# A change to a kernel

A Trainium2 kernel in raw Bass. Each change is traced through the code before it is run; then its result is given, and at the end why.

## The inputs

From the reference program:

~~~python
D_MODEL = 1024
BATCH = 1
SEQ = 512
DEPTH = 1
D_BRANCH = 512
N_BRANCHES = 3
EPS = 1e-6
GMLP_CHUNK = 128
GMLP_GROUPS = 4
GMLP_GDIM = D_BRANCH // GMLP_GROUPS
GLA_HEADS = 4
GLA_DK = D_BRANCH // 2 // GLA_HEADS
GLA_DV = D_BRANCH // GLA_HEADS
GLA_GATE_RANK = 16
GLA_GATE_TAU = 16.0
GLA_CHUNK = 64
DSA_HEADS = 4
DSA_HDIM = D_BRANCH // DSA_HEADS
DSA_IDX_HEADS = 4
DSA_IDX_DIM = 64
DSA_QBLOCK = 128
DSA_TOPK_MAX = 256
N_BUCKETS = 32
MAX_DISTANCE = 128
N_GROUPS = 4
EXPERTS_PER_GROUP = 4
N_EXPERTS = N_GROUPS * EXPERTS_PER_GROUP
D_EXPERT = 256
TOPK_IN_GROUP = 2
IN_SIZES = (
    D_BRANCH, D_BRANCH,
    GLA_HEADS * GLA_DK, GLA_HEADS * GLA_DK,
    GLA_HEADS * GLA_DV, GLA_HEADS * GLA_DV,
    GLA_GATE_RANK,
    DSA_HEADS * DSA_HDIM, DSA_HEADS * DSA_HDIM, DSA_HEADS * DSA_HDIM,
    DSA_IDX_HEADS * DSA_IDX_DIM, DSA_IDX_DIM, DSA_IDX_HEADS,
    N_BRANCHES * D_MODEL,
)
N_IN = sum(IN_SIZES)
N_META = 16
BLOCK_Q = 128
META_PAD = BLOCK_Q - N_META
def setup_inputs(seed=0):
    out = dict(first_inputs(seed))
    for name, value in second_inputs(seed + 1).items():
        if name != "x":
            out[name + "_2"] = value
    return out
def setup_inputs(seed=0):
    import zlib
    import numpy as np
    out = dict(_drawn_inputs(seed))
    spreads = {}
    factors = {'gmlp_ln_g': 4.503,
     'gmlp_ln_b': 22.964,
     'gmlp_b_s': 2.959,
     'gla_b_gate': 6.052,
     'gla_norm_g': 3.163,
     'dsa_qnorm_g': 8.0,
     'dsa_knorm_g': 8.0,
     'b_branch_gate': 4.775,
     'b_group': 51.369,
     'b_router': 44.499,
     'b_forget_2': 4.888,
     'g_ffn2_post_2': 3.684,
     'rel_bias': 4.629}
    for name, (base, spread) in spreads.items():
        noise = np.random.default_rng([zlib.crc32(name.encode()), seed]).standard_normal(out[name].shape)
        drawn = base * np.exp(spread * noise) if base else spread * noise
        out[name] = __import__('jax').numpy.asarray(drawn.astype(out[name].dtype))
    for name, factor in factors.items():
        out[name] = (out[name] * factor).astype(out[name].dtype)
    return out
~~~

## The kernel

This version passes the check below. Parts that the changes do not touch are left out, as marked.

~~~python
from contextlib import ExitStack
import numpy as np
import concourse.bass as bass
from concourse import mybir
F32 = mybir.dt.float32
F32R = mybir.dt.float32r
ALU = mybir.AluOpType
ACT = mybir.ActivationFunctionType
AX = mybir.AxisListType.X
P = 128
D = 1024
SQ_OWN = 3
KT = D // P
SEQ = 512
META = 16
TALL = SEQ + META
# ... lines 17 to 20 left out
RING = 3
CH = 2048
SLOTS = 4
TOPK = 128
# ... lines 25 to 33 left out
CHUNK = 64
SUB = 16
D_FF = 2816
FF_UNITS = D_FF // 256
# ... lines 38 to 59 left out
        self.eng, self.ready, self.free = eng, ready, free
        self.g = 0
        self.more = 0
    def claim(self):
        if self.g >= SLOTS:
            self.eng.wait_ge(self.free[self.g % SLOTS], self.g // SLOTS + self.more)
        return self.g % SLOTS
    def made(self, ins):
        ins.then_inc(self.ready[self.g % SLOTS], 1)
        self.g += 1
    def arrive(self):
        self.eng.wait_ge(self.ready[self.g % SLOTS], self.g // SLOTS + 1 + self.more)
        return self.g % SLOTS
    def release(self, ins):
        ins.then_inc(self.free[self.g % SLOTS], 1)
        self.g += 1
    def skip(self, n=1):
        self.g += n
    def wait_released(self, g):
        self.eng.wait_ge(self.free[g % SLOTS], g // SLOTS + 1 + self.more)
# ... lines 80 to 83 left out
        self.eng, self.sem, self.n, self.more = eng, sem, 0, 0
    def mark(self, ins):
        self.n += 1
        ins.then_inc(self.sem, 1)
        return self.n
    def wait(self, n=None):
        self.eng.wait_ge(self.sem, (self.n if n is None else n) + self.more)
# ... lines 91 to 97 left out
def build(nc, a, one_hot, out):
    with ExitStack() as ctx:
        BASE = 1280
        names = {}
        def at(name, off, shape, dt=F32):
            names[name] = off
            return nc.alloc_sbuf_tensor_at(name, [P] + list(shape), dt, offset=off)
        def sem(name):
            return ctx.enter_context(nc.semaphore(name))
        PS = ctx.enter_context(nc.psum_tensor("PS", [P, SLOTS, 2, 512], F32))
        B = BASE
        w_raw = at("w_raw", B, [RING, CH])
        w_lo = at("w_lo", B, [RING, CH], F32R); B += RING * CH * 4
        w_hi = at("w_hi", B, [RING, CH], F32R); B += RING * CH * 4
        R = at("R", B, [KT, TALL]); B += KT * TALL * 4
        HF_OFF = B
        Hf = at("Hf", B, [KT, TALL]); B += KT * TALL * 4
        HH_AT = B
        HH = at("HH", B, [KT, TALL], F32R); B += KT * TALL * 4
        HL_AT = B
        HL = at("HL", B, [KT, TALL], F32R); B += KT * TALL * 4
# ... lines 119 to 151 left out
        def ar(name, off, shape, dt=F32):
            assert off + int(np.prod(shape)) * 4 <= room, (name, off, room)
            return at(name, A0 + off, shape, dt)
        def hf(name, off, shape, dt=F32):
            assert off + int(np.prod(shape)) * 4 <= 3 * KT * TALL * 4
            return at(name, HF_OFF + off, shape, dt)
# ... lines 158 to 219 left out
        mod_late = ar("mod_late", 86016, [2, KT, 256])
# ... lines 221 to 228 stand in the diff
        permT = ar("permT", 40960, [NTOK, SEQ], F32R)
        ysort = ar("ysort", 0, [NTOK, D])
        XSH = hf("XSH", 0, [NTOK, KT, P], F32R)
        XSL = hf("XSL", 16384, [NTOK, KT, P], F32R)
# ... lines 233 to 250 left out
        for x, off in enumerate([BASE + 16384 * q for q in range(3)] + [A0 + 81920, A0 + 49152, A0 + 16384]):
# ... lines 252 to 278 left out
        free = [sem(f"psum_free{s}") for s in range(SLOTS)]
        w_in_sem = [sem(f"chunk_landed{s}") for s in range(RING)]
        hi_done = sem("chunk_hi_done")
        split = sem("chunk_split")
# ... lines 283 to 306 left out
        hraw_ready = sem("h_ready")
        hh_ready = sem("h_hi_ready")
        hl_ready = sem("h_lo_ready")
        act_link = sem("act_link")
        dve_link = sem("dve_link")
# ... lines 312 to 335 left out
        yh_ready = sem("y_hi_ready")
# ... lines 337 to 342 stand in the diff
        tmh_ready = sem("h2_rows_hi_ready")
# ... lines 344 to 376 left out
        n_p1, n_m1, n_wo = len(P1), 18, 4
        n_ff, n_p2, n_m2 = 3 * FF_UNITS, 12, 12
# ... lines 379 to 381 left out
        KQV = [c0 for _, c0 in P2[:6]]
        FORGET_AT, FOX_FROM = 1, 3
        FOX = [(m, i) for m in range(4) for i in range(NTOK)]
# ... lines 385 to 390 stand in the diff
            if n < MOD1:
# ... lines 392 to 394 left out
        def _(sp):
            count = [0, 0]
            def load(src, shape_k, n, more=0):
                c = count[0]
                if c >= RING:
                    sp.wait_ge(begun, c - RING + 2 + more)
                dst = w_raw[:, c % RING, :].rearrange("p (k n) -> p k n", k=shape_k)
                sp.dma_start(dst, src).then_inc(w_in_sem[c % RING], 16)
# ... lines 403 to 405 left out
            def load_mod(n):
# ... lines 407 to 410 left out
                dst, landed, _ = mod_slot(n)
                sp.dma_start(dst, wk("w_mod")[:, :, 256 * n:256 * n + 256]).then_inc(landed, 16)
# ... lines 413 to 463 left out
            def swiglu_loads(gate, up, down, units):
                load(gate(0), KT, 256)
                load(up(0), KT, 256)
                c0 = count[0]
# ... lines 468 to 529 left out
        def _(pool):
# ... lines 531 to 542 left out
            pool.affine_select(out=tri[:, :], in_=ones[:, :], compare_op=ALU.is_ge, fill=0.0, base=0,
                               pattern=[[1, P]], channel_multiplier=-1).then_inc(consts, 1)
            pool.affine_select(out=outside[:, :], in_=outside[:, :], compare_op=ALU.is_ge, fill=OUTSIDE, base=0,
                               pattern=[[-1, P]], channel_multiplier=1).then_inc(consts, 1)
# ... lines 547 to 552 stand in the diff
            for c in range(1, RING):
                split_chunk(c, c)
            rounds = (BEFORE_MOE - RING) // RING
            assert RING * (rounds + 1) == BEFORE_MOE
            with pool.Fori(0, rounds) as i:
                for s in range(RING):
                    split_chunk(RING + s, s, i)
            pool.wait_ge(area_free, 1)
            pool.iota(iota[:, :], pattern=[[1, SEQ]], base=0, channel_multiplier=0,
# ... lines 562 to 573 stand in the diff
            mm = nc.tensor.matmul
            cur = {"c": 0, "more": 0}
            def begin_chunk():
                c = cur["c"]
                pe.wait_ge(split, c + 1 + cur["more"])
                cur["c"] += 1
                cur["fresh"] = True
                return c % RING
            def product(o, l, r, **k):
                ins = mm(o, l, r, **k)
                if cur["fresh"]:
                    ins.then_inc(begun, 1)
                    cur["fresh"] = False
                return ins
# ... lines 588 to 594 left out
            def fm_chunk(nk, mt, rh, rl_, T, after=None):
                s_w = begin_chunk()
                hi = w_hi[:, s_w, :].rearrange("p (k n) -> p k n", k=nk)
                lo = w_lo[:, s_w, :].rearrange("p (k n) -> p k n", k=nk)
                for m in range(mt):
                    s = W.claim()
                    for k in range(nk):
                        cs = slice(P * m, P * m + P)
                        if cur["h"] is not None and m == 0:
                            pe.wait_ge(hl_ready, cur["h"] + k + 1)
                        ins = three(outs_of(s, T), (hi[:, k, cs], lo[:, k, cs]), (rh(k), rl_(k)), k == 0, k == nk - 1)
                    W.made(ins)
                    if after is not None:
                        after(m)
                cur["h"] = None
            def h_operands(t0_, T):
                return (lambda k: HH[:, k, t0_:t0_ + T]), (lambda k: HL[:, k, t0_:t0_ + T])
            def tm_chunk(tiles, after=None):
                s_w = begin_chunk()
                hi = w_hi[:, s_w, :].rearrange("p (k n) -> p k n", k=KT)
                lo = w_lo[:, s_w, :].rearrange("p (k n) -> p k n", k=KT)
                for t, (t_0, tn) in enumerate(tiles):
                    s = W.claim()
                    for k in range(KT):
                        for n, (l, r) in enumerate(((HH, hi), (HH, lo), (HL, hi))):
                            ins = product(PS[0:tn, s, 0, 0:256], l[:, k, t_0:t_0 + tn], r[:, k, :],
                                          start=k == 0 and n == 0, stop=k == KT - 1 and n == 2)
# ... lines 622 to 627 stand in the diff
                G, J = token_groups(T)
# ... lines 629 to 634 left out
            def sum_squares(T, sq, last=KT - 1):
                G, J = token_groups(T)
                s = W.claim()
                for k in range(last + 1):
                    if k == last and last < KT - 1:
                        hcount["sum"] += 1
                        pe.wait_ge(sqsum_ready, hcount["sum"])
                    else:
                        pe.wait_ge(sq_ready, hcount["sq"] + k + 1)
# ... lines 644 to 648 left out
            def spread_root(T):
                hcount["rs"] += 1
                pe.wait_ge(rs_ready, hcount["rs"])
                spread_rms(0, T)
            def norm(T):
                sum_squares(T, Hf, SQ_OWN)
                spread_root(T)
            def await_h(now=True):
                if now:
                    pe.wait_ge(hl_ready, hcount["hl"] + KT)
                else:
                    cur["h"] = hcount["hl"]
                hcount["hl"] += KT
# ... lines 662 to 1016 left out
            def gate_up_half(u, half):
# ... lines 1018 to 1027 left out
                hi = m_hi[x][:, :].rearrange("p (g k f) -> p g k f", g=2, k=4)
                lo = m_lo[x][:, :].rearrange("p (g k f) -> p g k f", g=2, k=4)
# ... lines 1030 to 1042 left out
            def down(u):
                x = chunk_c(u) % M_SLOTS
                blk, ee = u // N_GRP, u % N_GRP
                pe.wait_ge(m_landed[x], 32 * (chunk_c(u) // M_SLOTS + 1))
                pe.wait_ge(at_ready, u + 1)
                if ee == 0 and blk >= 2:
                    pe.wait_ge(y_added, blk - 1)
                w = m_raw[x][:, :].rearrange("p (k n) -> p k n", k=2)
                for k in range(2):
                    for b in range(2):
                        ins = mm(PS[:, 2 + blk % 2, b, :], m_aT[:, k, :], w[:, k, 512 * b:512 * b + 512],
                                 start=ee == 0 and k == 0, stop=ee == N_GRP - 1 and k == 1)
                ins.then_inc(m_used, 1)
# ... lines 1056 to 1066 left out
            for m in range(KT):
                s = W.claim()
                for j in range(NTOK):
                    for n, ys in enumerate((YSH[:, j, :], YSL[j][:, :])):
                        ins = mm(PS[:, s, 0, :], ys[:, P * m:P * m + P], permT[:, j, :],
# ... lines 1072 to 1105 stand in the diff
            tok5 = [(META + P * t, P) for t in range(NTOK)] + [(0, META)]
            full, real = h_operands(0, TALL), h_operands(META, SEQ)
            def fox_logits(m, i):
# ... lines 1109 to 1131 left out
                last = []
                for e in range(2):
                    for cs in cols:
                        c0 = max(cs.start, d0)
# ... lines 1136 to 1141 left out
            def fox_transposes(x):
                m, i = FOX[x]
                pe.wait_ge(pn2_ready, x + 1)
                for part in range(1 if i < NTOK - 1 else 2):
                    s = W.claim()
                    for e in range(2) if i < NTOK - 1 else (part,):
                        src = pr2[:, x % 3, e, :]
# ... lines 1149 to 1151 left out
                        b, c0 = (e, P * (i + 1)) if i < NTOK - 1 else (1, 0)
# ... lines 1153 to 1185 left out
            for n_p, (kind, c0) in enumerate(P2):
# ... lines 1187 to 1202 left out
                else:
                    fm_chunk(KT, 2, *full, TALL, after)
            while at_step["n"] < len(FOX) + 4:
                fox_step()
            merge(2, YH2, YL2, META)
# ... lines 1208 to 1215 stand in the diff
                for half in range(2):
# ... lines 1217 to 1221 left out
            assert cur["c"] == NCHUNK
        @block.scalar
        def _(act):
# ... lines 1225 to 1231 stand in the diff
                return ap if T <= 512 else ap.rearrange("p (b n) -> p b n", b=2)
            def evac(out_, func=ACT.Copy, src=None, **k):
# ... lines 1234 to 1239 left out
            def norm(T, src, shift=None, split=True, tiles=True):
                for k in range(KT):
                    if tiles:
                        W.wait_released(W.g - KT + k)
                    else:
                        n_["r"] += 1
                        act.wait_ge(r_ready, n_["r"])
# ... lines 1247 to 1254 stand in the diff
                        n_["hraw"] += 1
                        act.wait_ge(hraw_ready, n_["hraw"])
# ... lines 1257 to 1260 left out
                    af(HH[:, k, 0:T], Hf[:, k, 0:T], ACT.Copy).then_inc(hh_ready, 1)
            hi = {"c": 0, "rounds": 0}
            def next_hi():
                c = hi["c"]
# ... lines 1265 to 1274 stand in the diff
            for t in range(NTOK):
                L.mark(af(sq_scratch[:, t, :], x_tok[:, t, :], ACT.Square, accum_out=ssq[:, t:t + 1]))
            L.wait()
            af(rsc[:, 0:NTOK], ssq[:, :], ACT.Sqrt, scale=1.0 / D, bias=eps[:, 0:1]).then_inc(root_ready, 1)
            act.wait_ge(cols_ready, 1)
            af(c_act[:, :], C1[:, V1["c"]:V1["c"] + KT], ACT.Silu).then_inc(cact_ready, 1)
            real = lambda k: R[:, k, META:TALL]
            every = lambda k: R[:, k, 0:TALL]
# ... lines 1283 to 1292 left out
            for k in range(KT):
                h, gain, shift = Hf[:, k, 0:SEQ], gain1[:, k:k + 1], modc[:, k:k + 1]
                if k % 2:
                    L(af(h, h, ACT.Identity, bias=shift, scale=gain))
                    af(HH[:, k, 0:SEQ], h, ACT.Copy).then_inc(hh_ready, 1)
                else:
                    af(HH[:, k, 0:SEQ], h, ACT.Identity, bias=shift, scale=gain).then_inc(hh_ready, 1)
# ... lines 1300 to 1302 left out
            af(w_small_hi[:, :, :], w_small[:, :, :], ACT.Copy).then_inc(small_hi, 1)
# ... lines 1304 to 1324 left out
            def gla_out(h):
                evac(og[:, h, :].rearrange("p (c b t) -> p b c t", b=2, t=CHUNK),
                     src=lambda s: PS[:, s, :, 0:SEQ // 2].rearrange("p b (c t) -> p b c t", t=CHUNK))
# ... lines 1328 to 1564 left out
            for t in range(NTOK):
# ... lines 1566 to 1569 left out
                af(TMH[:, t, :, :].rearrange("p k (m a) -> p m a k", a=16),
                   PS[:, s, :, :].rearrange("p b (m a k) -> p (b m) a k", a=16, k=KT), ACT.Copy).then_inc(tmh_ready, 1)
# ... lines 1572 to 1574 left out
            for k in range(KT):
# ... lines 1576 to 1579 left out
                act.sem_inc(xs_hi, 1)
# ... lines 1581 to 1586 left out
            def block_hi(blk):
                j = act.value_load(sched[0:1, 0, blk:blk + 1], min_val=0, max_val=NTOK - 1)
                af(XBH[:, blk % 2, :, :].rearrange("p k n -> p (k n)"),
                   XSH[:, bass.ds(j, 1), :, :].rearrange("p j k n -> p (j k n)"), ACT.Copy).then_inc(xb_hi, 1)
# ... lines 1591 to 1594 left out
            def silu_of(u):
                act.wait_ge(m_used, chunk_b(u) + 1)
                af(m_sg[:, :], PS[:, 0, u % 2, 0:256], ACT.Silu).then_inc(sg_ready, 1)
            def act_rows(u):
# ... lines 1599 to 1601 left out
                af(m_aT[:, :, :].rearrange("p k n -> p (k n)"), PS[:, 1, u % 2, 0:256], ACT.Copy).then_inc(at_ready, 1)
# ... lines 1603 to 1606 left out
            for n in range(UNITS):
# ... lines 1608 to 1616 left out
                if n % N_GRP == 0 and n // N_GRP >= N_GRP:
                    sorted_y = n // N_GRP - N_GRP
                    act.wait_ge(y_added, sorted_y + N_GRP)
                    af(YSH[:, sorted_y, :], ysort[:, sorted_y, :], ACT.Copy).then_inc(ysh_ready, 1)
            act.wait_ge(y_added, BLOCKS)
            af(YSH[:, NTOK - 1, :], ysort[:, NTOK - 1, :], ACT.Copy).then_inc(ysh_ready, 1)
# ... lines 1623 to 1659 stand in the diff
            def forget():
# ... lines 1661 to 1667 left out
            def fox_exp(x):
# ... lines 1669 to 1671 left out
                for e in range(2):
                    if e == 0 or i == NTOK - 1:
                        s = W.arrive()
                    src = PS[:, s, e, 0:n_all] if i < NTOK - 1 else PS[:, s, :, :].rearrange("p b n -> p (b n)")[:, 0:n_all]
# ... lines 1676 to 1741 left out
            for _ in range(4):
# ... lines 1743 to 1750 stand in the diff
                    s = W.arrive()
                    ins = af(o_tok[:, t, 512 * half:512 * half + 512], ps(s), ACT.Copy)
                    W.release(ins)
                    W.wait_released(W.g - 1)
                    act.sem_inc(o_ready, 1)
        @block.vector
        def _(dve):
            W = PsumWalk(dve, ready, free)
# ... lines 1759 to 1765 stand in the diff
                return ap if T <= 512 else ap.rearrange("p (b n) -> p b n", b=2)
            def h_lo(T):
                for k in range(KT):
# ... lines 1769 to 1774 stand in the diff
                    dve.wait_ge(sq_ready, n_["sq"] + k + 1)
                    ins = tt(total, total, sq[:, k, 0:T], ALU.add)
# ... lines 1777 to 1781 left out
            def norm(T, src, gain, post=None, split=True):
                G, J = token_groups(T)
                add_squares(Hf, T)
                W.wait_released(W.g)
                W.skip()
                v_.reciprocal(rsc[0:G, 0:J], rsc[0:G, 0:J]).then_inc(rs_ready, 1)
                apply_rms(T, src, gain, post, split)
            def apply_rms(T, src, gain, post=None, split=True):
                s = W.arrive()
                for k in range(KT):
# ... lines 1792 to 1794 left out
                    elif post is None:
                        ins.then_inc(hraw_ready, 1)
                    else:
                        L.mark(ins)
                if post is not None:
                    L.wait()
                    W.wait_released(W.g - 1)
                    for k in range(KT):
# ... lines 1803 to 1808 stand in the diff
                n = n_["mod"]
                n_["mod"] += 1
# ... lines 1811 to 1819 left out
                stt(o, raw[:, KT - 1, :], c_act[:, KT - 1:KT], o, ALU.mult, ALU.add).then_inc(macc_ready, 1)
                if n >= MOD1:
                    dve.wait_ge(macc_ready, d + 1)
                    dve.sem_inc(mod_used, 1)
# ... lines 1824 to 1832 left out
            dve.sem_inc(cols_ready, 1)
# ... lines 1834 to 1848 left out
            def mod_sum(n):
                d = mod_dve(n)
                dve.wait_ge(mod_scaled, n - 1)
                v_.tensor_reduce(macc[:, d % 2, :].unsqueeze(2), mod_early[n][:, :, :].rearrange("p k n -> p n k"), AX, ALU.add).then_inc(
# ... lines 1853 to 1879 left out
            def scores(x0):
                for x in range(x0, x0 + 4):
# ... lines 1882 to 1885 left out
                    src = relu_s[:, x % 2, 0:w]
# ... lines 1887 to 1891 left out
            rounds = [(i, r) for i in (1, 2, 3) for r in range(TOPK // 8)]
# ... lines 1893 to 1960 left out
            HEADS = [(dq, eps[:, 2:3]), (dk, C1[:, kn:kn + 1]), (og, C1[:, gn:gn + 1])]
# ... lines 1962 to 2338 left out
            blocks = []
# ... lines 2340 to 2347 left out
            L.wait()
# ... lines 2349 to 2361 left out
            def add_block(blk):
                dve.wait_ge(m_used, chunk_c(N_GRP * blk + N_GRP - 1) + 1)
                y = ysort[:, bass.ds(blocks[blk], 1), :].rearrange("p j n -> p (j n)")
                tt(y, y, PS[:, 2 + blk % 2, :, :].rearrange("p b n -> p (b n)"), ALU.add).then_inc(y_added, 1)
            def sorted_lo(j):
                dve.wait_ge(ysh_ready, j + 1)
                tt(YSL[j][:, :], ysort[:, j, :], YSH[:, j, :].bitcast(F32), ALU.subtract).then_inc(ysl_ready, 1)
# ... lines 2369 to 2387 left out
            sorted_lo(NTOK - 1)
# ... lines 2389 to 2435 stand in the diff
            def c2(n):
                return lambda k: C2[:, 8 * n + k:8 * n + k + 1]
            L.mark(ts(gain1[:, :], C2[:, 8:16], 0.5, None, ALU.mult))
            L.mark(ts(gain2[:, :], C2[:, 40:48], 0.5, None, ALU.mult))
# ... lines 2440 to 2447 stand in the diff
            L.mark(ts(selF[:, :], ones[:, 0:8], 0.0, None, ALU.mult))
            L.mark(v_.tensor_copy(identR[:, :], ident[:, :]))
            L.mark(v_.tensor_copy(outR[:, :], outside[:, :]))
            L.wait()
            for b in range(4):
                L.mark(v_.tensor_copy(selF[32 * b:32 * b + 8, :], ident[32 * b:32 * b + 8, 32 * b:32 * b + 8]))
            L.wait()
            def forget_sums():
# ... lines 2456 to 2464 left out
                dve.sem_inc(negF_ready, 1)
# ... lines 2466 to 2547 left out
            merge([ya2[:, k, :] for k in range(4)] + [pc[:, k, META:TALL] for k in range(4)], YH2, YL2, sg2, mt2, 2)
# ... lines 2549 to 2559 stand in the diff
_INS = ["x", "c", "w_mod", "b_mod", "g_norm1", "g_norm2", "w_in", "gmlp_ln_g", "gmlp_ln_b", "gmlp_w_s", "gmlp_b_s",
# ... lines 2561 to 2582 left out
~~~

## The check

Each version is built for the chip and then run in the instruction-level simulator with its race detector on. The run must end, and the outputs must be finite and agree with the reference within bounds. A version can fail by a data race, a semaphore race, a deadlock, NaN or inf, wrong values, a read of memory that it has not written, or a refusal by the build. The simulator fills memory that was never written with NaN and refuses most reads of bytes that still belong to an earlier tile. The race detector takes semaphore waits and drains, with what follows from them, as order. Queue order serves between TensorE's matmuls and transposes, except in the row-tile case below; on another engine it does not order a compute instruction's write after an earlier compute instruction's read, whatever the distance. It also counts as data races, when nothing orders them, two engines on one PSUM bank and 32-partition quadrant, reads included; two matmuls from different row tiles of one tiling mode into one bank and quadrant; and two Pool instructions in which different Q7 cores both read or both write the same 16 partitions, the cores being counted from each operand's start partition. A wait on an engine's compute instruction covers its earlier compute instructions. Most reads of SBUF or PSUM bytes last written under another tensor's name are refused, padding included.

## Change 1, to the kernel above

~~~diff
--- before.py
+++ after.py
@@ -221,8 +221,20 @@
         yacc = ar("yacc", 0, [KT, TALL])
         ah = ar("ah", 16896, [2, 2, TALL], F32R)
         al = ar("al", 25344, [2, 2, TALL], F32R)
-        actf = ar("actf", 33792, [2, TALL])
-        sg = ar("sg", 38016, [2, TALL])
+        sg = hf("sg", 0, [2, TALL])
+        actf = hf("actf", 4224, [2, TALL])
+        fu = hf("fu", 8448, [TALL // 2])
+        fx = hf("fx", 9504, [TALL // 2])
+        fp = hf("fp", 10560, [TALL // 2])
+        HHx = ar("HHx", 33792, [3, 4, TALL // 2], F32R)
+        HLx = ar("HLx", 46464, [3, 4, TALL // 2], F32R)
+        HXr = ar("HXr", 46464, [3, 4, TALL // 2])
+        HLr = at("HLr", HL_AT, [KT, TALL])
+        wx_raw, wx_lo, wx_hi = [], [], []
+        for x, off in enumerate((77824, 90112, 65536)):
+            wx_raw.append(ar(f"wx_raw{x}", off, [3, 4, P]))
+            wx_lo.append(ar(f"wx_lo{x}", off, [3, 4, P], F32R))
+            wx_hi.append(ar(f"wx_hi{x}", off + 6144, [3, 4, P], F32R))
         TMH = ar("TMH", 0, [NTOK, KT, P], F32R)
         TML = ar("TML", 16384, [NTOK, KT, P], F32R)
         perm = ar("perm", 32768, [NTOK, SEQ], F32R)
@@ -337,6 +349,18 @@
         yl_ready = sem("y_lo_ready")
         merged_ready = sem("merged_ready")
         moe_act = sem("swiglu_act_ready")
+        wn_ready = sem("chunk_block_sum_in_place_ready")
+        wx_ready = sem("chunk_extra_blocks_ready")
+        hix_done = sem("chunk_extra_hi_done")
+        splitx = sem("chunk_extra_split")
+        hp_ready = sem("h_block_lo_by_pool_ready")
+        t_ready = sem("h_block_sums_ready")
+        t3_ready = sem("h_block_difference_ready")
+        fp_ready = sem("first_block_product_copied")
+        gate_sum = sem("gate_blocks_summed")
+        gate_silu = sem("gate_silu_done")
+        actf_ready = sem("swiglu_product_ready")
+        ah_ready = sem("swiglu_product_hi_ready")
         area_free = sem("projection_tiles_taken")
         h2_ready = sem("h2_tile_ready")
         iota_ready = sem("iota_ready")
@@ -385,6 +409,18 @@
         NCHUNK = n_p1 + n_m1 + n_wo + n_ff + n_p2 + n_m2 + n_wo + n_ff
         BEFORE_MOE = n_p1 + n_m1 + n_wo
         block = ctx.enter_context(nc.Block())
+        FF_AT = (BEFORE_MOE, BEFORE_MOE + n_ff + n_p2 + n_m2 + n_wo)
+        HH_AT_FF = (2 * KT, 4 * KT + 12)
+        def seven(c):
+            for b in FF_AT:
+                if 0 <= c - b < n_ff - 1:
+                    return c - b < 2 or (c - b - 2) % 3 < 2
+            return False
+        def seven_made(c):
+            return sum(seven(x) for x in range(c))
+        def weight_blocks(w):
+            w = w.rearrange("p (k n) -> p k n", k=KT)
+            return w[:, 0:4, 0:P], w[:, 4:8, 0:P], w[:, 0:4, P:2 * P], w[:, 4:8, P:2 * P]
         def mod_dve(n):
             return n - sum(m < n for m in MOD_PE)
         def mod_slot(n):
@@ -547,6 +583,31 @@
             def split_chunk(c, s, more=0):
                 pool.wait_ge(hi_done, c + 1 + more * RING)
                 pool.tensor_tensor(w_lo[:, s, :], w_raw[:, s, :], w_hi[:, s, :].bitcast(F32), ALU.subtract).then_inc(split, 1)
+            def split_seven(c, s, more=0):
+                pool.wait_ge(wx_ready, seven_made(c) + 1 + more * 2)
+                split_chunk(c, s, more)
+                pool.wait_ge(hix_done, seven_made(c) + 1 + more * 2)
+                pool.tensor_tensor(wx_lo[s][:, :, :, :], wx_raw[s][:, :, :, :], wx_hi[s][:, :, :, :].bitcast(F32),
+                                   ALU.subtract).then_inc(splitx, 1)
+            def h_blocks(n, T):
+                H, base = T // 2, HH_AT_FF[n]
+                pool.wait_ge(hh_ready, base + KT)
+                pool.tensor_tensor(HL[:, 4:8, 0:H], Hf[:, 4:8, 0:H], HH[:, 4:8, 0:H].bitcast(F32), ALU.subtract).then_inc(hp_ready, 1)
+                pool.tensor_tensor(HXr[:, 1, :, 0:H], Hf[:, 4:8, H:T], Hf[:, 0:4, H:T], ALU.subtract).then_inc(t3_ready, 1)
+                pool.wait_ge(hh_ready, base + KT + 3)
+                pool.wait_ge(t3_ready, n + 1)
+                pool.tensor_tensor(HLx[:, 1, :, 0:H], HXr[:, 1, :, 0:H], HHx[:, 1, :, 0:H].bitcast(F32), ALU.subtract).then_inc(hp_ready, 1)
+                pool.tensor_tensor(HL[:, 4:8, H:T], Hf[:, 4:8, H:T], HH[:, 4:8, H:T].bitcast(F32), ALU.subtract).then_inc(hp_ready, 1)
+            def swiglu_splits(n, T):
+                c = FF_AT[n]
+                split_seven(c, c % RING)
+                split_seven(c + 1, (c + 1) % RING)
+                h_blocks(n, T)
+                with pool.Fori(0, FF_UNITS - 1) as i:
+                    split_seven(c + 2, (c + 2) % RING, i)
+                    split_seven(c + 3, (c + 3) % RING, i)
+                    split_chunk(c + 4, (c + 4) % RING, i)
+                split_chunk(c + n_ff - 1, (c + n_ff - 1) % RING)
             split_chunk(0, 0)
             pool.wait_ge(small_hi, 1)
             pool.tensor_tensor(w_small_lo[:, :, :], w_small[:, :, :], w_small_hi[:, :, :].bitcast(F32), ALU.subtract).then_inc(small_split, 1)
@@ -562,12 +623,15 @@
                       allow_small_or_imprecise_dtypes=True).then_inc(iota_ready, 1)
             pool.affine_select(out=triS[:, :], in_=ones[:, :], compare_op=ALU.is_ge, fill=0.0, base=-1,
                                pattern=[[1, P]], channel_multiplier=-1).then_inc(iota_ready, 1)
-            rounds = (NCHUNK - BEFORE_MOE) // RING
+            swiglu_splits(0, TALL)
+            mixer_at = FF_AT[0] + n_ff
+            rounds = (FF_AT[1] - mixer_at) // RING
             with pool.Fori(0, rounds) as i:
                 for s in range(RING):
-                    split_chunk(BEFORE_MOE + s, s, i)
-            for c in range(BEFORE_MOE + RING * rounds, NCHUNK):
+                    split_chunk(mixer_at + s, (mixer_at + s) % RING, i)
+            for c in range(mixer_at + RING * rounds, FF_AT[1]):
                 split_chunk(c, c % RING)
+            swiglu_splits(1, SEQ)
         @block.tensor
         def _(pe):
             W = PsumWalk(pe, ready, free)
@@ -622,6 +686,33 @@
                     W.made(ins)
                     if after is not None:
                         after(t)
+            xcount = {"n": 0, "more": 0}
+            def seven_products(T, h_from=None):
+                s_w = begin_chunk()
+                H = T // 2
+                w_n = [weight_blocks(w[:, s_w, :]) for w in (w_hi, w_lo)]
+                w_x = [w[s_w] for w in (wx_hi, wx_lo)]
+                h_n, h_x = (HH, HL), (HHx, HLx)
+                left = [[w[0], w[1], w[2], x[:, 0], x[:, 1], w[3], x[:, 2]] for w, x in zip(w_n, w_x)]
+                right = [[h[:, 0:4, 0:H], h[:, 4:8, 0:H], h[:, 0:4, H:T], x[:, 0, :, 0:H], x[:, 1, :, 0:H], x[:, 2, :, 0:H],
+                          h[:, 4:8, H:T]] for h, x in zip(h_n, h_x)]
+                for n in range(7):
+                    if n == 3:
+                        pe.wait_ge(splitx, xcount["n"] + 1 + xcount["more"])
+                        xcount["n"] += 1
+                    if n % 2 == 0:
+                        s = W.claim()
+                    if h_from is not None:
+                        if n in (1, 4, 6):
+                            pe.wait_ge(hp_ready, h_from[1] + (1, 4, 6).index(n) + 1)
+                        else:
+                            pe.wait_ge(hl_ready, h_from[0] + (0, 2, 3, 5).index(n) + 1)
+                    for k in range(4):
+                        for x, (l, r) in enumerate(((0, 0), (0, 1), (1, 0))):
+                            ins = product(PS[:, s, n % 2, 0:H], left[l][n][:, k, :], right[r][n][:, k, :],
+                                          start=k == 0 and x == 0, stop=k == 3 and x == 2)
+                    if n % 2 == 1 or n == 6:
+                        W.made(ins)
             hcount = {"sq": 0, "sum": 0, "hl": 0, "hsq": 0, "mod": 0, "rs": 0}
             cur["h"] = None
             def spread_rms(c0, T):
@@ -1072,34 +1163,33 @@
                                  start=j == 0 and n == 0, stop=j == NTOK - 1 and n == 1)
                 W.made(ins)
             units_done = {"n": 0}
-            def swiglu(units, T, t0_):
-                rh_, rl_ = h_operands(t0_, T)
+            def swiglu(n, units, T):
                 base = units_done["n"]
-                def up():
-                    fm_chunk(KT, 2, rh_, rl_, T)
-                    fm_chunk(KT, 2, rh_, rl_, T)
+                def up(h_from=None):
+                    seven_products(T, h_from)
+                    seven_products(T)
                 def down(n, par, more=0):
                     pe.wait_ge(moe_act, base + n + 1 + more)
                     fm_chunk(2, KT, lambda k: ah[:, par, k, 0:T], lambda k: al[:, par, k, 0:T], T)
-                up()
-                c0, g0 = cur["c"], W.g
+                up((hcount["hl"], 3 * n))
+                hcount["hl"] += 4
+                c0, g0, x0 = cur["c"], W.g, xcount["n"]
                 pairs = (units - 1) // 2
                 with pe.Fori(0, pairs) as i:
-                    cur["c"], W.g = c0, g0
-                    cur["more"], W.more = i * 6, i * 6
+                    cur["c"], W.g, xcount["n"] = c0, g0, x0
+                    cur["more"], W.more, xcount["more"] = i * 6, i * 8, i * 4
                     for par in range(2):
                         up()
                         down(par, par, i * 2)
-                cur["c"], W.g = c0 + 6 * pairs, g0 + 24 * pairs
-                cur["more"], W.more = 0, 0
+                cur["c"], W.g, xcount["n"] = c0 + 6 * pairs, g0 + 32 * pairs, x0 + 4 * pairs
+                cur["more"], W.more, xcount["more"] = 0, 0, 0
                 for n in range(2 * pairs, units):
                     if n + 1 < units:
                         up()
                     down(n, n % 2)
                 units_done["n"] += units
             norm(TALL)
-            await_h(now=False)
-            swiglu(FF_UNITS, TALL, 0)
+            swiglu(0, FF_UNITS, TALL)
             norm(TALL)
             norm(TALL)
             await_h(now=False)
@@ -1208,8 +1298,7 @@
             out_projection()
             norm(SEQ)
             norm(SEQ)
-            await_h(now=False)
-            swiglu(FF_UNITS, SEQ, 0)
+            swiglu(1, FF_UNITS, SEQ)
             norm(SEQ)
             pe.wait_ge(r_done, 1)
             for t in range(NTOK):
@@ -1225,7 +1314,7 @@
             W = PsumWalk(act, ready, free)
             L = Link(act, act_link)
             af = nc.scalar.activation
-            n_ = {"r": 0, "hraw": 0, "hh": 0, "hn": 0, "lg": 0, "ysrc": 0, "merged": 0, "std": 0}
+            n_ = {"r": 0, "hraw": 0, "hh": 0, "hn": 0, "lg": 0, "ysrc": 0, "merged": 0, "std": 0, "t": 0, "t3": 0, "ff": 0}
             def ps(s, T=SEQ):
                 return PS[:, s, 0, 0:T] if T <= 512 else PS[:, s, 0:2, 0:T // 2]
             def sv(ap, T):
@@ -1247,8 +1336,30 @@
                     af(Hf[:, k, 0:T], src(k), ACT.Square).then_inc(sq_ready, 1)
                 root(T)
                 W.skip(1)
-                if split:
+                if split == "blocks":
+                    split_blocks(T)
+                elif split:
                     shift_and_split(T, shift)
+            def split_blocks(T):
+                H = T // 2
+                for k in range(KT):
+                    if k < KT - 1:
+                        n_["hraw"] += 1
+                        act.wait_ge(hraw_ready, n_["hraw"])
+                    else:
+                        W.wait_released(W.g - 1)
+                    w = H if k < 4 else T
+                    af(HH[:, k, 0:w], Hf[:, k, 0:w], ACT.Copy).then_inc(hh_ready, 1)
+                act.wait_ge(t_ready, n_["t"] + 1)
+                af(HH[:, 0:4, H:T], HLr[:, 0:4, H:T], ACT.Copy).then_inc(hh_ready, 1)
+                act.wait_ge(t_ready, n_["t"] + 2)
+                af(HHx[:, 0, :, 0:H], HXr[:, 0, :, 0:H], ACT.Copy).then_inc(hh_ready, 1)
+                act.wait_ge(t3_ready, n_["t3"] + 1)
+                af(HHx[:, 1, :, 0:H], HXr[:, 1, :, 0:H], ACT.Copy).then_inc(hh_ready, 1)
+                act.wait_ge(t_ready, n_["t"] + 3)
+                af(HHx[:, 2, :, 0:H], HXr[:, 2, :, 0:H], ACT.Copy).then_inc(hh_ready, 1)
+                n_["t"] += 3
+                n_["t3"] += 1
             def shift_and_split(T, shift=None):
                 for k in range(KT):
                     if k < KT - 1:
@@ -1265,10 +1376,16 @@
                 if c >= NCHUNK:
                     return
                 rounds = hi["rounds"]
-                act.wait_ge(w_in_sem[c % RING], 16 * (c // RING + 1) + rounds * 16)
+                if seven(c):
+                    act.wait_ge(wn_ready, seven_made(c) + 1 + rounds * 2)
+                else:
+                    act.wait_ge(w_in_sem[c % RING], 16 * (c // RING + 1) + rounds * 16)
                 if c >= RING:
                     act.wait_ge(begun, c - 1 + rounds * RING)
                 af(w_hi[:, c % RING, :], w_raw[:, c % RING, :], ACT.Copy).then_inc(hi_done, 1)
+                if seven(c):
+                    act.wait_ge(wx_ready, seven_made(c) + 1 + rounds * 2)
+                    af(wx_hi[c % RING][:, :, :, :], wx_raw[c % RING][:, :, :, :], ACT.Copy).then_inc(hix_done, 1)
                 hi["c"] += 1
             act.wait_ge(x_in, 16)
             act.wait_ge(consts, CONSTS)
@@ -1623,37 +1740,46 @@
             for _ in range(2):
                 next_hi()
             W.skip(KT)
-            def swiglu(units, T, last=False):
-                def gates(waits):
-                    b = W.g
+            def swiglu(units, T):
+                base = n_["ff"]
+                def silu(n):
+                    act.wait_ge(gate_sum, base + n + 1)
+                    af(sg[:, :, 0:T], sg[:, :, 0:T], ACT.Silu).then_inc(gate_silu, 1)
+                def product_hi(n, par):
+                    act.wait_ge(actf_ready, base + n + 1)
+                    af(ah[:, par, :, 0:T], actf[:, :, 0:T], ACT.Copy).then_inc(ah_ready, 1)
+                def first_product():
+                    s = W.arrive()
+                    af(fp[:, 0:T // 2], PS[:, s, 0, 0:T // 2], ACT.Copy).then_inc(fp_ready, 1)
+                    W.skip(4)
+                def unit(n, par):
+                    first_product()
                     next_hi()
-                    for m in range(2):
-                        if waits:
-                            W.wait_released(b - 10 + m)
-                        s = W.arrive()
-                        W.release(af(sv(sg[:, m, 0:T], T), ps(s, T), ACT.Silu))
+                    silu(n)
+                    first_product()
                     next_hi()
-                    W.skip(2)
-                gates(False)
-                g0, c0 = W.g, hi["c"]
-                W.wait_released(g0 - 2)
-                W.wait_released(g0 - 1)
-                pairs = (units - 1) // 2 - last
+                    product_hi(n, par)
+                act.wait_ge(hp_ready, 3 * (base // units) + 3)
+                unit(0, 0)
+                c0, g0 = hi["c"], W.g
+                pairs = (units - 1) // 2 - 1
                 with act.Fori(0, pairs) as i:
-                    W.g, W.more = g0, i * 6
                     hi["c"], hi["rounds"] = c0, i * 2
-                    for _ in range(2):
-                        gates(True)
+                    W.g, W.more = g0, i * 8
+                    for par in (1, 0):
+                        unit(i * 2 + (2 - par), par)
                         next_hi()
                         W.skip(KT)
-                W.g, W.more = g0 + 24 * pairs, 0
                 hi["c"], hi["rounds"] = c0 + 6 * pairs, 0
-                for n in range(2 * pairs, units):
-                    if n + 1 < units:
-                        gates(True)
+                W.g, W.more = g0 + 32 * pairs, 0
+                for n in range(2 * pairs + 1, units):
+                    unit(n, n % 2)
                     next_hi()
                     W.skip(KT)
-            norm(TALL, every)
+                next_hi()
+                W.skip(KT)
+                n_["ff"] += units
+            norm(TALL, every, split="blocks")
             swiglu(FF_UNITS, TALL)
             norm(TALL, lambda k: yacc[:, k, 0:TALL], split=False)
             norm(TALL, every, tiles=False)
@@ -1743,8 +1869,8 @@
                 next_hi()
             W.skip(8)
             norm(SEQ, y_real, split=False)
-            norm(SEQ, real, tiles=False)
-            swiglu(FF_UNITS, SEQ, last=True)
+            norm(SEQ, real, tiles=False, split="blocks")
+            swiglu(FF_UNITS, SEQ)
             norm(SEQ, y_real, split=False)
             for t in range(NTOK):
                 for half in range(2):
@@ -1759,7 +1885,7 @@
             L = Link(dve, dve_link)
             v_ = nc.vector
             tt, ts, stt = v_.tensor_tensor, v_.tensor_scalar, v_.scalar_tensor_tensor
-            n_ = {"r": 0, "hh": 0, "mod": 0, "hn": 0, "sq": 0, "p": 0, "y": 0}
+            n_ = {"r": 0, "hh": 0, "mod": 0, "hn": 0, "sq": 0, "p": 0, "y": 0, "fp": 0, "rounds": 0}
             def ps(s, T=SEQ):
                 return PS[:, s, 0, 0:T] if T <= 512 else PS[:, s, 0:2, 0:T // 2]
             def sv(ap, T):
@@ -1769,6 +1895,38 @@
                     n_["hh"] += 1
                     dve.wait_ge(hh_ready, n_["hh"])
                     tt(HL[:, k, 0:T], Hf[:, k, 0:T], HH[:, k, 0:T].bitcast(F32), ALU.subtract).then_inc(hl_ready, 1)
+            def h_blocks(T):
+                H, base = T // 2, n_["hh"]
+                assert base in HH_AT_FF
+                def lo(dst, src, hi_):
+                    tt(dst, src, hi_.bitcast(F32), ALU.subtract).then_inc(hl_ready, 1)
+                dve.wait_ge(hh_ready, base + 4)
+                lo(HL[:, 0:4, 0:H], Hf[:, 0:4, 0:H], HH[:, 0:4, 0:H])
+                n_t = 3 * HH_AT_FF.index(base)
+                tt(HLr[:, 0:4, H:T], Hf[:, 0:4, H:T], Hf[:, 0:4, 0:H], ALU.subtract).then_inc(t_ready, 1)
+                dve.wait_ge(hh_ready, base + KT)
+                dve.wait_ge(t_ready, n_t + 1)
+                tt(HXr[:, 0, :, 0:H], Hf[:, 4:8, H:T], HLr[:, 0:4, H:T], ALU.subtract).then_inc(t_ready, 1)
+                dve.wait_ge(hh_ready, base + KT + 1)
+                lo(HL[:, 0:4, H:T], HLr[:, 0:4, H:T], HH[:, 0:4, H:T])
+                dve.wait_ge(t_ready, n_t + 2)
+                tt(HXr[:, 2, :, 0:H], HXr[:, 0, :, 0:H], Hf[:, 4:8, 0:H], ALU.subtract).then_inc(t_ready, 1)
+                dve.wait_ge(hh_ready, base + KT + 2)
+                lo(HLx[:, 0, :, 0:H], HXr[:, 0, :, 0:H], HHx[:, 0, :, 0:H])
+                dve.wait_ge(hh_ready, base + KT + 4)
+                lo(HLx[:, 2, :, 0:H], HXr[:, 2, :, 0:H], HHx[:, 2, :, 0:H])
+                n_["hh"] += KT + 4
+            def weight_sums(c):
+                more, s = n_["rounds"], c % RING
+                n = seven_made(c) + 1
+                dve.wait_ge(w_in_sem[s], 16 * (c // RING + 1) + more * 16)
+                a11, a12, a21, a22 = weight_blocks(w_raw[:, s, :])
+                x = wx_raw[s]
+                tt(x[:, 1], a11, a21, ALU.subtract)
+                tt(a21, a21, a22, ALU.add).then_inc(wn_ready, 1)
+                dve.wait_ge(wn_ready, n + more * 2)
+                L(tt(x[:, 0], a21, a11, ALU.subtract))
+                tt(x[:, 2], a12, x[:, 0], ALU.subtract).then_inc(wx_ready, 1)
             def add_squares(sq, T):
                 total = sq[:, SQ_OWN, 0:T]
                 for k in range(SQ_OWN + 1, KT):
@@ -1803,6 +1961,8 @@
                         n_["r"] += 1
                         tt(post(k), post(k), Hf[:, k, 0:T], ALU.add).then_inc(r_ready, 1)
                     dve.wait_ge(r_ready, n_["r"])
+                elif split == "blocks":
+                    h_blocks(T)
                 elif split:
                     h_lo(T)
             def mod_products():
@@ -2389,47 +2549,80 @@
             for m in range(KT):
                 s = W.arrive()
                 W.release(stt(R[:, m, META:TALL], ps(s), modc[:, 40 + m:41 + m], R[:, m, META:TALL], ALU.mult, ALU.add))
+                if m in (4, 6):
+                    weight_sums(FF_AT[0] + m // 2 - 2)
             for b in range(1, 5):
                 W.wait_released(W.g - b)
             units_done = {"n": 0}
-            def swiglu(units, T):
+            def swiglu(f, units, T):
+                H = T // 2
+                at_ = FF_AT[f]
+                base = units_done["n"]
+                weight_sums(at_ + 2)
                 for k in range(KT):
                     L.mark(v_.memset(yacc[:, k, 0:T], 0.0))
                 L.wait()
-                base = units_done["n"]
-                def up(n, par, more=0):
-                    W.skip(2)
-                    for m in range(2):
-                        s = W.arrive()
-                        W.wait_released(W.g - 2)
-                        f = actf[:, m, 0:T]
-                        W.release(tt(sv(f, T), ps(s, T), sv(sg[:, m, 0:T], T), ALU.mult))
-                        W.wait_released(W.g - 1)
-                        L(v_.tensor_copy(ah[:, par, m, 0:T], f))
-                        ins = tt(al[:, par, m, 0:T], f, ah[:, par, m, 0:T].bitcast(F32), ALU.subtract)
-                        if m == 1:
-                            ins.then_inc(moe_act, 1)
-                def down():
+                def block_sums(dst):
+                    s0 = W.arrive()
+                    n_["fp"] += 1
+                    dve.wait_ge(fp_ready, n_["fp"] + n_["rounds"] * 2)
+                    tt(dst[:, 0, 0:H], fp[:, 0:H], PS[:, s0, 1, 0:H], ALU.add)
+                    W.skip(1)
+                    s1 = W.arrive()
+                    u_ = L.mark(tt(fu[:, 0:H], fp[:, 0:H], PS[:, s1, 1, 0:H], ALU.add))
+                    L.wait(u_)
+                    w_ = L.mark(tt(dst[:, 0, H:T], fu[:, 0:H], PS[:, s1, 0, 0:H], ALU.add))
+                    dve.sem_inc(free[s0], 1)
+                    W.skip(1)
+                    s2 = W.arrive()
+                    x_ = L.mark(tt(fx[:, 0:H], fu[:, 0:H], PS[:, s2, 0, 0:H], ALU.add))
+                    L.wait(x_)
+                    tt(dst[:, 1, H:T], fx[:, 0:H], PS[:, s1, 0, 0:H], ALU.add).then_inc(free[s1], 1)
+                    tt(dst[:, 1, 0:H], fx[:, 0:H], PS[:, s2, 1, 0:H], ALU.subtract).then_inc(free[s2], 1)
+                    W.skip(1)
+                    s3 = W.arrive()
+                    W.release(tt(dst[:, 0, H:T], dst[:, 0, H:T], PS[:, s3, 0, 0:H], ALU.add))
+                    W.wait_released(W.g - 1)
+                def gates():
+                    block_sums(sg)
+                    dve.sem_inc(gate_sum, 1)
+                def ups(n, par, more=0):
+                    block_sums(actf)
+                    dve.wait_ge(gate_silu, base + n + 1)
+                    tt(actf[:, :, 0:T], actf[:, :, 0:T], sg[:, :, 0:T], ALU.mult).then_inc(actf_ready, 1)
+                    dve.wait_ge(ah_ready, base + n + 1)
+                    tt(al[:, par, :, 0:T], actf[:, :, 0:T], ah[:, par, :, 0:T].bitcast(F32), ALU.subtract).then_inc(moe_act, 1)
+                def down(then=None):
                     for m in range(KT):
                         s = W.arrive()
                         y = sv(yacc[:, m, 0:T], T)
                         W.release(tt(y, y, ps(s, T), ALU.add))
-                up(0, 0)
-                pairs = (units - 1) // 2
-                g0, l0 = W.g, L.n
-                per = 4
+                        if m == 3 and then is not None:
+                            weight_sums(then)
+                dve.wait_ge(hp_ready, 3 * f + 3)
+                gates()
+                weight_sums(at_ + 3)
+                ups(0, 0)
+                pairs = (units - 1) // 2 - 1
+                g0, l0, f0 = W.g, L.n, n_["fp"]
+                def unit(n, c, par):
+                    gates()
+                    if c is not None:
+                        weight_sums(c)
+                    ups(n, par)
+                    down(None if c is None else c + 1)
                 with dve.Fori(0, pairs) as i:
                     W.g, L.n = g0, l0
-                    W.more, L.more = i * 6, i * per
-                    for par in range(2):
-                        up(i * 2 + (par + 1), 1 - par, i * 2)
-                        down()
-                W.g, L.n = g0 + 24 * pairs, l0 + per * pairs
-                W.more = L.more = 0
-                for n in range(2 * pairs, units):
-                    if n + 1 < units:
-                        up(n + 1, (n + 1) % 2)
-                    down()
+                    W.more, L.more, n_["rounds"] = i * 8, i * 16, i * 2
+                    unit(i * 2 + 1, at_ + 5, 1)
+                    unit(i * 2 + 2, at_ + 8, 0)
+                assert L.n - l0 == 16, L.n - l0
+                W.g, L.n, n_["fp"] = g0 + 32 * pairs, l0 + 16 * pairs, f0 + 4 * pairs
+                W.more = L.more = n_["rounds"] = 0
+                for n in range(2 * pairs + 1, units):
+                    c = at_ + 3 * n + 2
+                    unit(n, c if n + 1 < units else None, n % 2)
+                down()
                 units_done["n"] += units
                 for b in range(1, 5):
                     W.wait_released(W.g - b)
@@ -2440,8 +2633,8 @@
             L.wait()
             every = lambda k: R[:, k, 0:TALL]
             real = lambda k: R[:, k, META:TALL]
-            norm(TALL, every, c2(0))
-            swiglu(FF_UNITS, TALL)
+            norm(TALL, every, c2(0), split="blocks")
+            swiglu(0, FF_UNITS, TALL)
             norm(TALL, lambda k: yacc[:, k, 0:TALL], lambda k: gain1[:, k:k + 1], post=every)
             norm(TALL, every, c2(2))
             L.mark(ts(FS[:, :], ones[:, 0:1].to_broadcast([P, TALL]), 0.0, None, ALU.mult))
@@ -2549,11 +2742,13 @@
             for m in range(KT):
                 s = W.arrive()
                 W.release(v_.tensor_copy(yacc[:, m, 0:SEQ], ps(s)))
+                if m in (4, 6):
+                    weight_sums(FF_AT[1] + m // 2 - 2)
             for b in range(1, 5):
                 W.wait_released(W.g - b)
             norm(SEQ, lambda k: yacc[:, k, 0:SEQ], c2(3), post=real)
-            norm(SEQ, real, c2(4))
-            swiglu(FF_UNITS, SEQ)
+            norm(SEQ, real, c2(4), split="blocks")
+            swiglu(1, FF_UNITS, SEQ)
             norm(SEQ, lambda k: yacc[:, k, 0:SEQ], lambda k: gain2[:, k:k + 1], post=real)
             dve.sem_inc(r_done, 1)
 _OUT = (1, SEQ, D)
~~~

### Trace

1. Hunks in order.
   - Buffers: `sg` and `actf` move onto the `Hf` bytes; `fu`, `fx`, `fp` (also on the `Hf` bytes), `HHx`, `HLx`/`HXr` (same bytes), `HLr` (on `HL`) and three `wx_raw`/`wx_lo`/`wx_hi` sets are added.
   - Semaphores: twelve new ones, `wn_ready` to `ah_ready`.
   - Helpers: `FF_AT`, `HH_AT_FF`, `seven`, `seven_made`, `weight_blocks`.
   - Pool: `split_seven`, `h_blocks`, `swiglu_splits`, with the main loop re-cut around them.
   - TensorE: `seven_products` writes `PS[:, s, n % 2, 0:H]` in four slots per chunk; the swiglu counters become 32 slots (8 per slot semaphore), 6 chunks and 4 extra splits per pair.
   - ScalarE: `split_blocks`, a changed `next_hi`, a new `swiglu`.
   - VectorE: `h_blocks`, `weight_sums`, `block_sums`, a new `swiglu`, and `weight_sums` calls inside the two preceding loops at m = 4 and 6.

2. Shapes. T = 528 gives H = 264, so each product fills 264 of a bank's 512 fp32 columns. `HHx` needs 3*4*264*4 = 12672 bytes, 33792 to 46464; `HLx` ends at 59136. The `wx` sets cover 65536 to 102400 without overlap. The value of `room` is left out, so the space total cannot be formed; `ar` asserts it.

3. Are the h counters consistent? ScalarE's `split_blocks` increments `hh_ready` 8 + 1 + 1 + 1 + 1 = 12 times; VectorE adds `KT + 4` = 12. Bases 16 and 44: 16 + 12 = 28, and two ordinary splits of 8 give 44. `hl_ready` rises by 4 (products 0, 2, 3, 5), `hp_ready` by 3 (1, 4, 6). TensorE adds 4 to `hcount["hl"]`. Consistent.

4. Loop counts. `block_sums` marks L three times and runs twice per unit, giving 6; each `weight_sums` uses `L(...)` once, twice per unit, giving 2. Two units make 16, which the assert demands. Slots per unit are 4 + 4 + 8 = 16, per pair 32, so per slot 8, matching `i * 8`. `seven_made` advances 2 per unit and 4 per pair; the `rounds * 2` scaling with `rounds = i * 2` agrees.

5. Can `weight_sums(at_ + 2)` hang? Its load needs `begun >= c - 1`, meaning chunk `at_` has begun. TensorE begins `at_` with the low halves, already queued by VectorE's `h_blocks`, and the splits of `at_`, whose sums were made at m = 4. Chunk `at_ + 3` needs `at_ + 1` begun, which needs slots freed by `gates()`, issued earlier. No cycle is seen.

6. Is the old `wx_lo` of a chunk still being read when VectorE rewrites `wx_raw` for the chunk three later? The load's wait on `begun` means the next chunk's first product has completed, and TensorE completes in order; the `w_in_sem` wait passes that on. That closes it.

7. PSUM sharing. In `block_sums`, ScalarE reads bank 0 of s0, then VectorE waits `fp_ready` before reading bank 1. `dve.sem_inc(free[s0], 1)` comes after `L.wait(u_)`, which covers the first read. s1 is released by the last instruction that reads it, s2 and s3 likewise. No conflict appears here.

8. `weight_sums`, first call, c = `FF_AT[0]`, more = 0. The lines are
   `tt(x[:, 1], a11, a21, ALU.subtract)`
   `tt(a21, a21, a22, ALU.add).then_inc(wn_ready, 1)`.
   The first reads `a21` = `w_raw[:, s, ...]`, rows 0 to 3, columns 128 to 255. The second overwrites those same bytes. Does anything order the write after the earlier read? The first instruction has no increment, and no wait stands between the two. `dve.wait_ge(wn_ready, ...)` comes only after the write. The check does not take VectorE queue order as ordering a write after an earlier read. The Trainium skill's VectorE page says the drain after an operation is a start-to-start gap and that a semaphore removes the same-engine hazards it measured (read after write); its section on two unwaited instructions gives no ordering that would close this. So the pair is unordered.

9. Does data dependence rescue it? The first writes `x[:, 1]`, the second does not touch it; nothing links them. The pair recurs in every call, on every schedule.

10. The same form in VectorE's `h_blocks`: `HXr[:, 0]` is made by reading `HLr[:, 0:4, H:T]`, with `t_ready` n_t + 2 on completion. Then `dve.wait_ge(hh_ready, base + KT + 1)`, and `lo(HL[:, 0:4, H:T], HLr[...], ...)` overwrites the bytes just read. That `hh_ready` value comes from ScalarE's copy, which waited only `t_ready` n_t + 1, so it does not imply the read finished. The `t_ready` n_t + 2 wait stands after the write. A second unordered pair.

11. Also `HXr[:, 2]` reads `HXr[:, 0]`, and `lo(HLx[:, 0], ...)` overwrites it after `hh_ready` base + KT + 2, which follows only `t_ready` n_t + 2. The third increment, n_t + 3, is waited for only through base + KT + 4, later. A third pair.

12. Name rule: `lo` reads `HLr` or `HXr` and writes `HL` or `HLx` in one instruction; TensorE afterwards reads the new names. ScalarE's copies of `HLr` and `HXr` finish before the overwrites through `hh_ready`. Pool's `t3_ready` block is likewise read by ScalarE first, and Pool waits base + KT + 3. No refusal there.

13. Weighing. Counts, slots and liveness agree, and no build fault is visible. The same-engine overwrite of `a21` is met first, at m = 4 before the first swiglu, and is certain on every schedule; the `h_blocks` pairs follow. Values could still come out right, but the race detector is expected to report the write of `a21` against the preceding read.

Verdict before the run: it fails with a data race (chance of passing: 14 in 100).

### Result

The version passed the check. It also gave the right result on a Trainium2 chip.

## Why change 1 passed

A near version failed with a data race:

~~~text
RaceCondition: Single-core race (core 0)
WRITE(fx_173) without proper synchronization with prior op READ(Hf_53) which is Pool instruction #67, but this WRITE is only synchronized with Pool instructions through #66.
Prior Instruction I-1217 :  PL TensorTensor out=[dt.float32r@HL_55_set+2376:[[4224, 128], [528, 4], [1, 264]]] in=[dt.float32@Hf_53_set+2376:[[4224, 128], [528, 4], [1, 264]], dt.float32@HH_54_set+2376:[[4224, 128], [528, 4], [1, 264]]] op=AluOpType.subtract  update:S[h_block_lo_by_pool_ready]++1
[cut]
~~~

From that version to this one:

~~~diff
--- before.py
+++ after.py
@@ -1760,4 +1760,5 @@
                     next_hi()
                     product_hi(n, par)
+                act.wait_ge(hp_ready, 3 * (base // units) + 3)
                 unit(0, 0)
                 c0, g0 = hi["c"], W.g
@@ -2599,4 +2600,5 @@
                         if m == 3 and then is not None:
                             weight_sums(then)
+                dve.wait_ge(hp_ready, 3 * f + 3)
                 gates()
                 weight_sums(at_ + 3)
~~~

The riskiest place is the scratch laid over `Hf`. `fx = hf("fx", 9504, ...)` starts at element 9504/4 = 2376, which is `Hf[4, 264]`, since 4*528 + 264 = 2376. For T = 528, Pool's last `h_blocks` instruction reads `Hf[:, 4:8, H:T]` from that same element and then makes the third `hp_ready` increment.

VectorE writes `fx` once slot s2 arrives. That slot holds products 4 and 5. TensorE's waits up to there reach only the second `hp_ready` increment; the third is waited for at product 6. Without a further wait, the `fx` write is therefore ordered after Pool's second-last instruction but not its last. The near version's message says this: `WRITE(fx_173)` against a Pool read at `Hf_53_set+2376`, Pool instruction #67, synchronized only through #66.

Here `dve.wait_ge(hp_ready, 3 * f + 3)` stands before the first `gates()`. It needs 3 in the first swiglu and 6 in the second, so all of Pool's reads of `Hf` precede VectorE's first scratch write. The deciding rule, that an unordered write after another engine's read is a race, comes from the check and the message.

The trace in hindsight. Steps 8 to 11, and the verdict that step 13 drew from them, went wrong. They took `tt(a21, a21, a22, ALU.add)`, `lo(HL[:, 0:4, H:T], HLr[:, 0:4, H:T], ...)` and the `HLx[:, 0]` overwrite as unordered pairs that the detector would report; the run reported none. All three overwriting instructions also read the bytes they replace, element for element. Likely the detector then compares the write with that newer read; no message confirms this, and the check's printed wording does not state it. Step 13's "certain on every schedule" was thus unsupported. The VectorE page describes a drain between operations but says an instruction that is not held starts earlier, so it does not settle this order either; the chip run gave right results.

No step visited the `hf(...)` overlay, though step 1 named it. Comparing 9504 bytes with `Hf[:, 4:8, H:T]`, and `(1, 4, 6).index(n)` with slot s2, would have shown the real hazard and the wait that closes it. The counts in steps 2 to 4 hold.

To carry over. When scratch is moved onto a buffer that another engine still reads, turn offsets into elements and check that a wait covers that engine's last read, not just the increment behind the first data used.
